# A change to a kernel

A Trainium2 kernel in raw Bass. Each change is traced through the code before it is run; then its result is given, and at the end why.

## The inputs

From the reference program:

~~~python
D_MODEL = 1024
BATCH = 1
SEQ = 1024
DEPTH = 1
DEC_BATCH = 8
DEC_SEQ = 8
PAST_LEN = 512
PAGE_SIZE = 128
D_MIX = D_MODEL
D_SSM = D_MIX // 2
D_ATTN = D_MIX - D_SSM
SSM_GROUP = 16
N_SSM_GROUPS = D_SSM // SSM_GROUP
SSM_STATE = 64
DT_MIN = 1e-3
DT_MAX = 1e-1
HEAD_DIM = 64
N_HEADS = D_ATTN // HEAD_DIM
D_IN = D_SSM + 3 * D_ATTN + N_HEADS
Q_BLOCK = 128
N_EXPERTS = 64
TOP_K = 6
N_EXPERT_GROUPS = 8
TOPK_GROUPS = 4
D_EXPERT = 256
D_SHARED = 256
ROUTED_SCALE = 2.5
MOE_BLOCK = 128
EPS = 1e-6
kernel_name = 'hymba_s5_fox_moe_adaln_step'
~~~

The reference program's inputs, by name, type and shape:

~~~text
x_prompt: float32 [1, 1024, 1024]
x_sample: float32 [8, 8, 1024]
c_prompt: float32 [1, 1024]
c_sample: float32 [8, 1024]
cache_k: float32 [1, 40, 128, 8, 64]
cache_v: float32 [1, 40, 128, 8, 64]
cache_logf: float32 [1, 40, 128, 8]
state_ssm_re: float32 [1, 8, 32, 64]
state_ssm_im: float32 [1, 8, 32, 64]
page_table: int32 [8, 4]
w_ada: float32 [1, 1024, 6144]
b_ada: float32 [1, 6144]
g_norm1: float32 [1, 1024]
w_in: float32 [1, 1024, 2056]
b_fgate: float32 [1, 8]
ssm_lambda_re: float32 [1, 32, 64]
ssm_lambda_im: float32 [1, 32, 64]
ssm_log_step: float32 [1, 32]
ssm_b_re: float32 [1, 32, 64, 16]
ssm_b_im: float32 [1, 32, 64, 16]
ssm_c_re: float32 [1, 32, 16, 64]
ssm_c_im: float32 [1, 32, 16, 64]
ssm_d: float32 [1, 32, 16]
w_glu: float32 [1, 512, 512]
b_glu: float32 [1, 512]
g_ssm_out: float32 [1, 512]
g_attn_out: float32 [1, 512]
w_out: float32 [1, 1024, 1024]
g_norm2: float32 [1, 1024]
w_router: float32 [1, 1024, 64]
router_bias: float32 [1, 64]
w_exp_gate: float32 [1, 64, 1024, 256]
w_exp_up: float32 [1, 64, 1024, 256]
w_exp_down: float32 [1, 64, 256, 1024]
w_sh_gate: float32 [1, 1024, 256]
w_sh_up: float32 [1, 1024, 256]
w_sh_down: float32 [1, 256, 1024]
g_final: float32 [1024]
w_ada_final: float32 [1024, 2048]
b_ada_final: float32 [2048]
~~~

## The kernel

This version passes the check below. Parts that the changes do not touch are left out, as marked.

~~~python
from contextlib import ExitStack
import numpy as np
import concourse.bass as bass
from concourse import mybir
ALU = mybir.AluOpType
ACT = mybir.ActivationFunctionType
F32 = mybir.dt.float32
BF16 = mybir.dt.bfloat16
I32 = mybir.dt.int32
AX = mybir.AxisListType
P = 128
D = 1024
KD = D // P
SEQ = 1024
CH = 8
NC_ = SEQ // CH
NSEQ = 8
NS = NSEQ * CH
T = SEQ + NS
NT = 9
H = 8
DH = 64
DA = H * DH
KA = DA // P
G = 32
GP = G // 2
GI = 16
NST = 64
PAGES = 4
PAGE = 128
PAST = PAGES * PAGE
E = 64
TOPK = 6
TOPG = 4
FE = 256
SCALE_ROUTED = 2.5
EPS = 1e-6
NM = 9
NADG = 4
KPER = 2
NPIECE = 4
NEG = -1e30
MAGIC = 12582912.0
MAXPAIR = (T * TOPK // P + E + 1) // 2
GU_RING = 6
DOWN_RING = 5
MAXBLK = 128
LANE = 32
CAPS = (10, 9, 9, 8, 8, 7) + (6,) * 5 + (5,) * 11 + (4,) * 8 + (3,) * 16 + (2,) * 14 + (1,) * 4
TWO_PI = 2.0 * np.pi
C1 = 6.28125
C2 = TWO_PI - C1
PI_SAFE = 3.1415925
IN_COLS = DA + 3 * DA + H
def rows(t):
    return P if t < 8 else NS
def sorted_rounds():
    left = {m: [r for r in range(E) if CAPS[r] % 4 == m] for m in range(4)}
    items = [[r] for r in left[0]]
    while left[1] and left[3]:
        items.append([left[3].pop(0), left[1].pop()] if CAPS[left[3][0]] > 4 else [left[1].pop(0), left[3].pop()])
    for m in (1, 2):
        while len(left[m]) > 1:
            items.append([left[m].pop(0), left[m].pop()])
    assert not (left[1] + left[2] + left[3]) and sum(CAPS) % 4 == 0
    length = lambda it: -(-sum(CAPS[r] for r in it) // 4)
    last = [it for it in items if len(it) < length(it) and len(it) == 1]
    rest = [it for it in items if it not in last]
    spread = []
    for sign, shift in ((1, 0.2), (-1, 0.7), (0, 0.5)):
        same = [it for it in rest if (length(it) > len(it)) - (length(it) < len(it)) == sign]
        spread += [((i + shift) / len(same), it) for i, it in enumerate(same)]
    order, rounds = [], []
    for it in [it for _, it in sorted(spread)] + last:
        a, cap_a = len(order), CAPS[it[0]]
        order += it
        rounds += [[(0, 4, a, 4 * i)] for i in range(cap_a // 4)]
        if len(it) == 2:
            n, m = cap_a % 4, CAPS[it[1]] % 4
            low, high = (n, a, cap_a - n), (m, a + 1, 0)
            if n < m:
                low, high = high, low
            rounds.append([(0, low[0], *low[1:]), (low[0], n + m, *high[1:])])
            rounds += [[(0, 4, a + 1, m + 4 * i)] for i in range(CAPS[it[1]] // 4)]
    return order, rounds
ORDER, ROUNDS = sorted_rounds()
NR = len(ROUNDS)
LAST_ROUND = [max(b for b, gs in enumerate(ROUNDS) if any(g[2] == k for g in gs)) for k in range(E)]
assert NR % 2 == 0
def col_tiles(b):
    gs = ROUNDS[b]
    if len(gs) == 1 or gs[0][1] == 2 and gs[1][1] == 4:
        return [g[:3] for g in gs]
    return [(lane, lane + 1, g[2]) for g in gs for lane in range(g[0], g[1])]
class Slots:
    def __init__(self, filled, drained):
        self.filled, self.drained = filled, drained
        self.count = [0] * len(filled)
        self.use = {}
    def fill(self, pe, key, s):
        if self.count[s]:
            pe.wait_ge(self.drained[s], self.count[s])
        self.count[s] += 1
        self.use[key] = (s, self.count[s])
    def full(self, ins, key):
        ins.then_inc(self.filled[self.use[key][0]], 1)
    def wait_full(self, eng, key):
        s, n = self.use[key]
        eng.wait_ge(self.filled[s], n)
    def empty(self, ins, key):
        ins.then_inc(self.drained[self.use[key][0]], 1)
    def wait_empty(self, eng, key):
        s, n = self.use[key]
        eng.wait_ge(self.drained[s], n)
def hymba_program(nc, ap, out):
    ctx = ExitStack()
    with ctx:
        def sem(name):
            return ctx.enter_context(nc.semaphore(name))
        arena_t = ctx.enter_context(nc.sbuf_tensor("arena", [P, 48928], F32))
        tail_t = ctx.enter_context(nc.sbuf_tensor("tail", [P, 4280], F32))
        psum = ctx.enter_context(nc.psum_tensor("psum", [P, 8, 512], F32))
        h2_dram = nc.dram_tensor("h2_rows", (T, D), F32, kind="Internal").ap()
        x1_dram = nc.dram_tensor("x1_tiles", (P, NT * D), F32, kind="Internal").ap()
        y_dram = nc.dram_tensor("moe_rows", (2 * (T + P), D), F32, kind="Internal").ap()
        def arena(at, *shape, dt=F32, parts=P):
            n = int(np.prod(shape))
            v = arena_t[0:parts, at:at + (n if dt != BF16 else (n + 1) // 2)]
            if dt != F32:
                v = v.bitcast(dt)
            names = "abcd"[:len(shape)]
            if len(shape) > 1:
                v = v.rearrange(f"p ({' '.join(names)}) -> p {' '.join(names)}", **dict(zip(names[1:], shape[1:])))
            return v
        tail_at = [0]
        def small(*shape, dt=F32, parts=P):
            n = int(np.prod(shape))
            n4 = n if dt != BF16 else (n + 1) // 2
            at = tail_at[0]
            tail_at[0] += n4
            assert tail_at[0] <= 4280, tail_at
            v = tail_t[0:parts, at:at + n4]
            if dt != F32:
                v = v.bitcast(dt)
            names = "abcd"[:len(shape)]
            if len(shape) > 1:
                v = v.rearrange(f"p ({' '.join(names)}) -> p {' '.join(names)}", **dict(zip(names[1:], shape[1:])))
            return v
        slot = [psum[:, 0:2, :].rearrange("p a b -> p (a b)"), psum[:, 2:4, :].rearrange("p a b -> p (a b)")] + [psum[:, b, :] for b in range(4, 8)]
        slots = Slots([sem(f"slot_filled{i}") for i in range(6)], [sem(f"slot_drained{i}") for i in range(6)])
        ident = small(P)
        iota_row = small(P)
        iota_part = small(1)
        ones_col = small(1)
        pack_t = small(100)
        mod_t = small(64, NM)
        a1 = small(KD, NM)
        a2 = small(KD, NM)
        af = small(KD, NM)
        tri = small(P, dt=BF16)
        ones_b = small(P, dt=BF16)
        rstd = small(NT)
        ssq = small(NT)
        x_buf = small(2, D)
        x_buf_at = tail_at[0] - 2 * D
        hT = arena(0, KD, T)
        ada_w = arena(8704, 2, KPER, 4 * 512)
        U = arena(8704, G, NC_ + NSEQ)
        Hp = arena(13056, 2, GP, NC_ + 1)
        w_u = arena(17184, KD, 512)
        S = arena(17184, 2, GP, NC_ + NSEQ)
# ... lines 172 to 179 left out
        BP = arena(25632, 2, GP, 8, GI)
        u8 = arena(25632, G, CH, GI, parts=NSEQ)
        CP = arena(29728, 2, GP, 9, GI)
        BS = arena(34336, GP, 2, 2, NST)
        M = arena(38432, G, P)
# ... lines 185 to 228 left out
        v_new = arena(45600, 2, DA, parts=CH)
        head_mask = arena(47712, DA, parts=NS)
        o_masked = arena(48224, DA, parts=NS)
        lf_pages = x_buf.rearrange("p a b -> p (a b)")[:, 0:256].rearrange("p (j n) -> p j n", j=PAGES)
        lf_s = x_buf.rearrange("p a b -> p (a b)")[0:NS, 256:776]
        c_s = x_buf.rearrange("p a b -> p (a b)")[0:NS, 776:1296]
        sel_seq = x_buf.rearrange("p a b -> p (a b)")[0:NS, 1296:1808].rearrange("p (b n) -> p b n", b=NSEQ)
        sel_row = x_buf.rearrange("p a b -> p (a b)")[0:NS, 1808:1928]
        new_mask = x_buf.rearrange("p a b -> p (a b)")[0:NS, 1928:1936]
        same_tok = x_buf.rearrange("p a b -> p (a b)")[0:NS, 1936:1944]
        s_one = x_buf.rearrange("p a b -> p (a b)")[0:NS, 1944:1952]
        causal = small(P)
        att_one = small(16)
        w_out = arena(21536, KD, D)
        oT = arena(0, KA, T)
        h2T = arena(4352, KD, T)
        x1 = arena(39200, NT, D)
        gate_rows = arena(29728, 2, D)
        h2_tok = arena(31776, 2, D)
        w_router = arena(33824, KD, E)
        a8 = small(2, GP)
        b_fg = small(1, parts=H)
        rstd_y = small(NT)
        pages_t = small(NSEQ * PAGES, parts=1).bitcast(I32)
        y = arena(21536, CH, G, GI)
        y8 = arena(25632, CH, G, GI, parts=NSEQ)
        sq_junk = arena(13056, D)
        fin_out = arena(47648, 2, 2 * P)
        sig = arena(45600, 2, 512)
        lf_b = x_buf.rearrange("p a b -> p (a b)")[0:H, 0:T]
        lf_c = arena(39200, T, parts=H)
        lf_tok = arena(40288, NT * H)
        c_tok = arena(40432, CH * H)
        sq_o = arena(8704, DA)
        sq_x1 = arena(4352, D)
        gate_s = arena(9216, KD, NS)
        fin_s_cols = arena(19456, 3, KD, NS)
        h2_row = arena(0, 2, D)
        sh_gu = arena(13056, KD, 2 * FE)
        sh_d = arena(17152, 2, D)
        gu_ring = arena(4096, GU_RING, 2, KD * FE)
        down_ring = [arena(28672, 2 * D)] + [arena(39200 + 2 * D * i, 2 * D) for i in range(DOWN_RING - 1)]
        x_rows = arena(0, 2, D)
        xTs = arena(2048, 2, KD, P)
        y_buf = arena(31776, 2, D)
        sh_g = arena(33824, 2, FE)
        sh_u = [arena(19200, FE), arena(4096, FE)]
        e_g = sh_g
        h_row = arena(48416, 2, FE)
        scores = arena(34336, NT, E)
        biased = arena(34912, NT, E)
        masked = arena(35488, NT, E)
        sel_f = arena(36064, NT, E)
        rank = arena(36640, NT, E)
        sort8 = arena(37216, NT, 8, 8)
        sel_b = arena(37792, NT, E, dt=BF16)
        g_score = arena(38080, NT, 8)
        g_left = arena(38152, NT, 8)
        top8 = arena(38224, NT, 8)
        cnt = arena(38296, E)
        nblk = arena(38360, E)
        ends = arena(38424, E)
        below = arena(38488, E)
        r_bias = arena(38552, E)
        blk_expert = arena(38616, 1)
        blk_base = arena(38617, 1)
        blk_tmp = arena(38618, 1)
        pad_row = arena(38619, 1)
        denom = arena(38620, NT)
        n_pairs_t = arena(38629, 1, parts=1).bitcast(I32)
        slot_cols = arena(38716, 2, 5)
        slot_v = arena(38636, 3)
        g_idx = arena(38644, 2).bitcast(I32)
        s_idx = arena(38646, 2).bitcast(I32)
        blk_rank = arena(38832, 2, 2, NT)
        tok_cols = arena(38736, 2, NT, 10, dt=BF16)
        onehot = arena(34336, 2, NT, P, dt=BF16)
        xb = x_buf.rearrange("p a b -> p (a b)")
        tok_all = xb[:, 0:1440].bitcast(BF16).rearrange("p (t e c) -> p t e c", t=NT, e=E)
        base_t = xb[:, 1440:1568]
        expert_i = xb[0:1, 1568:1696].bitcast(I32)
        sorted_i = arena(35488, E, parts=1).bitcast(I32)
        cap_row = arena(35552, E)
# ... lines 312 to 330 left out
        CHUNKS = [(0, 512), (512, 1024), (1024, T)]
        ATT = [(i, h) for h in range(H) for i in range(8)]
        N_PACK = 45
        N_PHYS = ap["cache_k"].shape[1]
        GLU_TILES = (range(0, 8), range(8, 9), range(0))
        CB_AT = 3
        def pt_keys(it):
            return range(0, ATT[it][0] + 1, 4)
        def groups_of(q):
            return range(8 * (q // 2) + q % 2, 8 * (q // 2 + 1), 2)
        def y_tile(t):
            return y[:, t].rearrange("p g i -> p (g i)")
        def square_y(act, i):
            n, m = divmod(i, KA)
            c0, c1 = CHUNKS[n]
            act.wait_ge(ys_ready, i + 1)
            if n and m == 0:
                slots.wait_full(act, ("SS", n - 1))
            act.activation(sq[:, m, 0:c1 - c0], ysT[:, m, c0:c1], ACT.Square).then_inc(sq_ready, 1)
# ... lines 350 to 402 left out
        (ones_set, fg_exp, ss_root, smp_pool, gate_ready, rows_stored, o_done, o_sq, x1_ready, x1_sq, xn2_ready, rstd2_ready, h2_ready, scores_ready,
         sh_gu_out, sh_h, ys2_ready, routed, blocks_ready, table_ready, shared_stored, ld_rb, ld_shared, idx_mm, turned, gu_done,
         ht_turned, down_done, onehot_ready, idx_read, xt_copied, h_done, ht_copied, y_act, y_dve, scatter_done, idx_done, g_done,
         rank_step, slot_step, row_step, pool_tick, scattered, routed_done, rows_ready, x2_ready, x2_sq, y_out_ready, pad_scores, cols_ready) = (sem(n) for n in (
# ... lines 407 to 409 left out
            "rank_step slot_step row_step pool_tick scattered routed_done rows_ready x2_ready x2_sq y_out_ready pad_scores cols_ready").split())
        ld_gu = [sem(f"ld_gu{i}") for i in range(GU_RING)]
        ld_down = [sem(f"ld_down{i}") for i in range(DOWN_RING)]
        gathered, stored_h2, stored_ys = ([sem(f"{n}{i}") for i in range(2)] for n in "gathered stored_h2 stored_ys".split())
        ld_y = [sem(f"ld_y{t}") for t in range(NT)]
        steps = {"dve": 0, "act": 0, "pool": 0}
        def dlink(ins):
            steps["dve"] += 1
            ins.then_inc(dve_step, 1)
            nc.vector.wait_ge(dve_step, steps["dve"])
        def alink(ins):
            steps["act"] += 1
            ins.then_inc(act_step, 1)
            nc.scalar.wait_ge(act_step, steps["act"])
        def plink(ins):
            steps["pool"] += 1
            ins.then_inc(pool_step, 1)
            nc.gpsimd.wait_ge(pool_step, steps["pool"])
        def store(eng, dst, src, s=None, n=16):
            if s is None:
                n_stored[0] += 16
                eng.dma_start(dst, src).then_inc(stored, 16)
            else:
                eng.dma_start(dst, src).then_inc(s, 16)
        hT_tile = hT[:, :, 0:SEQ].rearrange("p k (c t) -> p t k c", t=CH)
        def tile_of(buf, t, k=None):
            if t == 8:
                return buf[:, :, SEQ:T] if k is None else buf[:, k, SEQ:T]
            v_ = buf[:, :, 0:SEQ].rearrange("p k (c t) -> p t k c", t=CH)[:, t]
            return v_ if k is None else v_[:, k]
        block = ctx.enter_context(nc.Block())
        @block.tensor
        def _(pe):
# ... lines 443 to 463 left out
            def turn_mod(g):
                slots.wait_empty(pe, ("ADA", g))
                fill(pe, ("ADT", g), 4 + g % 2)
                for i in range(4):
                    ins = pe.transpose(slot[4 + g % 2][:, i * P:(i + 1) * P], mod_row[:, g % 2, i * P:(i + 1) * P], ident)
                full(ins, ("ADT", g))
# ... lines 470 to 501 left out
            def project_u(t):
                slots.wait_empty(pe, ("X", t))
                if t == 0:
                    pe.wait_ge(ld["wu"], 16)
                fill(pe, ("U", t), 2 + t % 2)
                for k in range(KD):
                    ins = pe.matmul(slot[2 + t % 2][0:rows(t), :], tile_of(hT, t, k), w_u[:, k, :], start=(k == 0), stop=(k == KD - 1))
                full(ins, ("U", t))
# ... lines 510 to 561 left out
            def turn_y(t):
                if t == 8:
                    pe.wait_ge(moved, 32 * CH)
                fill(pe, ("YT", t), 2 + t % 2)
                for k in range(KA):
                    src = y_s[:, k * P:(k + 1) * P] if t == 8 else y_tile(t)[:, k * P:(k + 1) * P]
                    ins = pe.transpose(slot[2 + t % 2][:, k * P:k * P + rows(t)], src, ident[0:rows(t), 0:rows(t)])
                full(ins, ("YT", t))
# ... lines 570 to 572 left out
            def sum_squares(n):
                c0, c1 = CHUNKS[n]
                pe.wait_ge(sq_ready, 4 * (n + 1))
                fill(pe, ("SS", n), 5)
                for t in range(c0 // P, (c1 + P - 1) // P):
                    for k in range(KA):
                        ins = pe.matmul(slot[5][0:rows(t), t:t + 1], sq[:, k, t * P - c0:t * P - c0 + rows(t)], ones_col, start=(k == 0), stop=(k == KA - 1))
                full(ins, ("SS", n))
# ... lines 581 to 624 left out
            def spread_sums(h, s_):
                fill(pe, ("CB", h), s_)
                for n in range(2):
                    ins = pe.matmul(slot[s_][:, n * 512:(n + 1) * 512], ident[0:H, h:h + 1].to_broadcast([H, P]), c_row[:, n * 512:(n + 1) * 512], start=True, stop=True)
                full(ins, ("CB", h))
            spread_sums(0, 0)
            slots.wait_empty(pe, ("V", 7))
            def logits(it):
                i, h = ATT[it]
                fill(pe, ("L", it), it % 2)
                for c0 in range(0, (i + 1) * P, 512):
                    c1 = min(c0 + 512, (i + 1) * P)
                    ins = pe.matmul(slot[it % 2][:, c0:c1], qT[:, h, i * P:(i + 1) * P], kT[:, h // 2, c0:c1], start=True, stop=True)
                full(ins, ("L", it))
            def weigh(it):
                i, h = ATT[it]
                fill(pe, ("O", it), 4 + it % 2)
                for j in range(i + 1):
                    if j % 4 == 0:
                        slots.wait_empty(pe, ("PT", it, j))
                    ins = pe.matmul(slot[4 + it % 2][:, 0:DH], pt[:, it % 2, j * P:(j + 1) * P], v[:, j, h * DH:(h + 1) * DH], start=(j == 0), stop=(j == i))
                full(ins, ("O", it))
# ... lines 647 to 668 left out
            def turn_keys(b):
                pe.wait_ge(ld_page[b % 2], 16 * PAGES * (b // 2 + 1))
                for j in range(KA):
                    s_, at = ((1, 0), (1, PAST), (2, 0), (3, 0))[j]
                    if j != 1:
                        fill(pe, ("SK", b, j), s_)
                    for m in range(PAGES):
                        ins = pe.transpose(slot[s_][:, at + m * PAGE:at + (m + 1) * PAGE], kpg[:, b % 2, m, j * P:(j + 1) * P], ident)
                    if j:
                        full(ins, ("SK", b, 0 if j == 1 else j))
            def add_rows(b):
                slots.wait_empty(pe, ("SO", b))
                if b == 0:
                    fill(pe, "SR", 5)
                ins = pe.matmul(slot[5][0:NS, :], sel_row[:, 56 - CH * b:56 - CH * b + NS], o_masked[:, :], start=(b == 0), stop=(b == NSEQ - 1))
                if b < NSEQ - 1:
                    ins.then_inc(smp_om, 1)
                else:
                    full(ins, "SR")
# ... lines 688 to 732 left out
            def project_out(t, half):
                fill(pe, ("W", t, half), half)
                for n in range(2):
                    for k in range(KA):
                        lhs = tile_of(oT, t, k) if half else ysT[:, k, t * P:t * P + rows(t)]
                        ins = pe.matmul(slot[half][0:rows(t), n * 512:(n + 1) * 512], lhs, w_out[:, half * KA + k, n * 512:(n + 1) * 512], start=(k == 0), stop=(k == KA - 1))
                full(ins, ("W", t, half))
# ... lines 740 to 753 left out
            def second_norm(t):
                slots.wait_empty(pe, ("X2", t))
                fill(pe, ("H2", t), 1)
                for k in range(KD):
                    ins = pe.transpose(slot[1][0:rows(t), k * P:(k + 1) * P], h2T[:, k, t * P:t * P + rows(t)], ident)
                full(ins, ("H2", t))
                fill(pe, ("R", t), 4)
                for k in range(KD):
                    ins = pe.matmul(slot[4][0:rows(t), 0:E], h2T[:, k, t * P:t * P + rows(t)], w_router[:, k, :], start=(k == 0), stop=(k == KD - 1))
                full(ins, ("R", t))
            def shared_gate_up(t):
                fill(pe, ("GS", t), 2 + t % 2)
                for k in range(KD):
                    ins = pe.matmul(slot[2 + t % 2][0:rows(t), :], h2T[:, k, t * P:t * P + rows(t)], sh_gu[:, k, :], start=(k == 0), stop=(k == KD - 1))
                full(ins, ("GS", t))
# ... lines 769 to 781 left out
            def shared_down(t):
                pe.wait_ge(sh_h, t + 1)
                fill(pe, ("HS", t), 4)
                for k in range(2):
                    ins = pe.transpose(slot[4][:, k * P:k * P + rows(t)], h_row[0:rows(t), t % 2, k * P:(k + 1) * P], ident[0:rows(t), 0:rows(t)])
                full(ins, ("HS", t))
                slots.wait_empty(pe, ("HS", t))
                fill(pe, ("YS2", t), t % 2)
                for n in range(2):
                    for k in range(2):
                        ins = pe.matmul(slot[t % 2][0:rows(t), n * 512:(n + 1) * 512], hTs[:, k, 0:rows(t)], sh_d[:, k, n * 512:(n + 1) * 512], start=(k == 0), stop=(k == 1))
                full(ins, ("YS2", t))
            for s_ in (idx_mm, turned, gu_done, ht_turned, down_done):
                pe.sem_inc(s_, 2)
            def index(b, par):
                pe.wait_ge(onehot_ready, b + 1)
                pe.wait_ge(idx_read, b + 1)
                n = 10 if isinstance(b, int) and b < NR and len(ROUNDS[b]) == 2 else 5
                for i in range(NT):
                    ins = pe.matmul(slot[5][:, 0:n], onehot[:, par, i, :], tok_cols[:, par, i, 0:n], start=(i == 0), stop=(i == NT - 1))
                ins.then_inc(idx_mm, 1)
# ... lines 803 to 839 left out
            def turn(b, par, gathers):
                pe.wait_ge(gathered[par], gathers * 16)
                pe.wait_ge(xt_copied, b + 1)
                for k in range(KD):
                    ins = pe.transpose(slot[0][:, k * P:(k + 1) * P], x_rows[:, par, k * P:(k + 1) * P], ident)
                ins.then_inc(turned, 1)
            def weights_of(b, par, pair, loaded, n):
                depth = len(loaded)
                if isinstance(b, int) and b < NR:
                    for k in sorted({g[2] for g in ROUNDS[b]}):
                        pe.wait_ge(loaded[k % depth], n * (k // depth + 1))
                    return [(lo * LANE, hi * LANE, k % depth) for lo, hi, k in col_tiles(b)]
                at = (E + par) % depth
                pe.wait_ge(loaded[at], pair * n + n * (len(range(at, E, depth)) + 1))
                return [(0, P, at)]
            def gate_up(b, par, pair=0):
                pe.wait_ge(xt_copied, b + 2)
                pe.wait_ge(h_done, b + 1)
                tiles = weights_of(b, par, pair, ld_gu, 32)
                for k in range(KD):
                    for lo, hi, at in tiles:
                        gu = gu_ring[:, GU_RING - 1 - at, :, k * FE:(k + 1) * FE]
                        ins = pe.matmul(slot[2 + par][lo:hi, :].rearrange("p (u n) -> p u n", u=2), xTs[:, par, k, lo:hi], gu, start=(k == 0), stop=(k == KD - 1))
                ins.then_inc(gu_done, 1)
            def down(b, par, pair=0):
                pe.wait_ge(ht_copied, b + 2)
                pe.wait_ge(y_act, b + 1)
                pe.wait_ge(y_dve, b + 1)
                tiles = weights_of(b, par, pair, ld_down, 16)
                for n in range(2):
                    for k in range(2):
                        for lo, hi, at in tiles:
                            ins = pe.matmul(slot[1][lo:hi, n * 512:(n + 1) * 512], hTs[:, k, lo:hi], down_ring[at][:, k * D + n * 512:k * D + (n + 1) * 512], start=(k == 0), stop=(k == 1))
                ins.then_inc(down_done, 1)
            def turn_h(b, par):
                pe.wait_ge(h_done, b + 3)
                pe.wait_ge(ht_copied, b + 1)
                for k in range(2):
                    ins = pe.transpose(slot[4][:, k * P:(k + 1) * P], h_row[:, par, k * P:(k + 1) * P], ident)
                ins.then_inc(ht_turned, 1)
            def round_(b, par, gathers, pair=0, next_pair=0):
                gate_up(b + 1, 1 - par, next_pair)
                turn(b + 2, par, gathers)
                down(b, par, pair)
                turn_h(b + 1, 1 - par)
                index(b + 4, par)
# ... lines 886 to 909 left out
        def _(dve):
            full, empty = slots.wait_full, slots.empty
            tt, ts, stt, cp = dve.tensor_tensor, dve.tensor_scalar, dve.scalar_tensor_tensor, dve.tensor_copy
            def cmul(dr, di, ar, ai, br, bi, t, sign=1):
                dlink(tt(t, ai, bi, ALU.mult))
                dlink(tt(dr, ar, br, ALU.mult))
                dlink(tt(dr, dr, t, ALU.subtract))
                dlink(tt(t, ar, bi, ALU.mult))
                dlink(tt(di, ai, br, ALU.mult))
                if sign > 0:
                    dlink(tt(di, di, t, ALU.add))
                else:
                    dlink(stt(di, di, -1.0, t, ALU.mult, ALU.subtract))
# ... lines 923 to 989 left out
            def over_i(a, n=GI):
                return a.unsqueeze(2).to_broadcast([P, GP, n])
# ... lines 992 to 1114 left out
            def y_out(t):
                m = rows(t)
                full(dve, ("YT", t))
                empty(cp(yT[:, :, t * P:t * P + m], slot[2 + t % 2].rearrange("p (k c) -> p k c", k=KA)[:, :, 0:m]), ("YT", t))
# ... lines 1119 to 1170 left out
            def one_over_sum(it):
                dve.wait_ge(p_ready, it + 1)
                if it >= 4:
                    slots.wait_empty(dve, ("O", it - 4))
                dve.reciprocal(att_one[:, 4 + it % 4:5 + it % 4], att_one[:, 12 + it % 4:13 + it % 4]).then_inc(recip_ready, 1)
# ... lines 1176 to 1208 left out
            def keys_out(b):
                for j in (2, 3):
                    full(dve, ("SK", b, j))
                    empty(cp(k_ts[:, b % 2, j, :], slot[j]), ("SK", b, j))
# ... lines 1213 to 1254 left out
            for t in range(NT):
# ... lines 1256 to 1262 left out
                dlink(tt(mix, mix, gate_rows[0:m, int(t == 8), :], ALU.mult))
                tt(x1[0:m, t, :], x1[0:m, t, :], mix, ALU.add).then_inc(x1_ready, 1)
            dve.wait_ge(x1_sq, NT)
            dlink(ts(ssq, ssq, 1.0 / D, EPS, ALU.mult, ALU.add))
# ... lines 1267 to 1347 left out
            dlink(ts(release_f, iota_row[0:1, 0:2 * MAXPAIR], float(NR + 1), None, ALU.add))
            for row, depth in ((release_gu, GU_RING), (release_down, DOWN_RING)):
                for q in range(2):
                    ins = dve.memset(release_f[:, q:q + 1], float(LAST_ROUND[E - depth + q] + 3))
# ... lines 1352 to 1388 left out
            def rlink(ins, s_, val):
                ins.then_inc(s_, 1)
                dve.wait_ge(s_, val)
# ... lines 1392 to 1427 left out
            def hidden(b, par):
                dve.wait_ge(g_done, b + 1)
                dve.wait_ge(ht_turned, b + 1)
                by_f = lambda a: a.rearrange("r (p k) -> r p k", k=2)
                tt(h_row[:, par, :].rearrange("r (k p) -> r p k", k=2), by_f(e_g[:, par, :]), by_f(slot[2 + par][:, FE:2 * FE]), ALU.mult).then_inc(h_done, 1)
            def hidden_out(b):
                dve.wait_ge(ht_turned, b + 3)
                dve.wait_ge(down_done, b + 2)
                cp(hTs.rearrange("p k c -> p (k c)"), slot[4][:, 0:2 * P]).then_inc(ht_copied, 1)
            rank_rows(0, 0)
            rank_rows(1, 1)
            slot_index(0, 0)
            slot_index(1, 1)
            rank_rows(2, 0)
            slot_index(2, 0)
            rank_rows(3, 1)
            hidden(0, 0)
            hidden_out(0)
            slot_index(3, 1)
            rank_rows(4, 0)
            dve.wait_ge(shared_stored, 1)
            def round_(b, par, ahead=None):
                at = slice(b, b + 1) if isinstance(b, int) else bass.ds(b, 1)
                mixed = ROUNDS[b][0][1] % 4 if isinstance(b, int) and b < NR else 0
                hidden(b + 1, 1 - par)
                rank_rows(b + 5, 1 - par, ahead)
                dve.wait_ge(scatter_done, b + 1)
                rlink(ts(s_idx[:, par:par + 1], row_all[:, at], row_off[:, mixed:mixed + 1], None, ALU.add), row_step, b + 1)
                dve.wait_ge(down_done, b + 3)
                ts(y_buf[:, par, 512:D], slot[1][:, 512:D], w_all[:, at], None, ALU.mult).then_inc(y_dve, 1)
                hidden_out(b + 1)
                dve.wait_ge(y_act, b + 2)
                slot_index(b + 4, par)
            for b in range(NR):
                round_(b, b % 2, b + 5 - NR if b + 5 >= NR else None)
            with dve.Fori(0, n_pairs) as j:
                for par in range(2):
                    round_(j * 2 + (NR + par), par, j * 2 + (par + 5))
            dve.wait_ge(down_done, n_pairs * 2 + (NR + 2))
            for q, src in enumerate((mod_t[:, 40:48, 1:NM], af[:, :, 1:NM], mod_t[:, 48:56, 1:NM])):
                dlink(cp(fin_s_cols[:, q].rearrange("p k (b s) -> p k b s", b=NSEQ), src.unsqueeze(3).to_broadcast([P, KD, NSEQ, CH])))
            dve.sem_inc(cols_ready, 1)
            dve.wait_ge(rows_ready, 1)
            for t in range(NT + 2):
                if t < NT:
                    m, s_ = rows(t), int(t == 8)
                    dve.wait_ge(ld_y[t], 48)
                    dlink(tt(y_rows[0:m, t, :], y_rows[0:m, t, :], y_rows2[t][0:m, :], ALU.add))
                    dlink(tt(y_rows[0:m, t, :], y_rows[0:m, t, :], fin_rows[0:m, s_, :], ALU.mult))
                    tt(x1[0:m, t, :], x1[0:m, t, :], y_rows[0:m, t, :], ALU.add).then_inc(x2_ready, 1)
                if 1 <= t <= NT:
                    m = rows(t - 1)
                    dve.wait_ge(x2_sq, t)
                    ts(ssq[0:m, t - 1:t], ssq[0:m, t - 1:t], 1.0 / D, EPS, ALU.mult, ALU.add).then_inc(x_var, 1)
                if t >= 2:
                    i = t - 2
                    m, s_ = rows(i), int(i == 8)
                    dve.wait_ge(x_std, NT + 3 + i)
                    dlink(dve.reciprocal(rstd[0:m, i:i + 1], rstd[0:m, i:i + 1]))
                    dlink(stt(x1[0:m, i, :], x1[0:m, i, :], rstd[0:m, i:i + 1], fin_rows[0:m, 2 + s_, :], ALU.mult, ALU.mult))
                    tt(x1[0:m, i, :], x1[0:m, i, :], fin_rows[0:m, 4 + s_, :], ALU.add).then_inc(y_out_ready, 1)
        @block.scalar
        def _(act):
            full, empty = slots.wait_full, slots.empty
            f = act.activation
            act.wait_ge(ld["cond"], 32)
            alink(f(cond_act, cond, ACT.Silu))
            act.sem_inc(cs_ready, 1)
            sv = [s5_small[:, i, :] for i in range(24)]
            r, r2, sn, cs = sv[6:10]
            act.wait_ge(s5_angles, 1)
            alink(f(sn, r, ACT.Sin))
            f(cs, r2, ACT.Sin).then_inc(s5_trig, 1)
            def mod_out(g):
                full(act, ("ADT", g))
                for j in range(4):
                    for i in range(4):
                        c = 16 * g + 4 * j + i
                        last = i == 3 and j == 3
                        ins = f(mod_t[:, c, :], slot[4 + g % 2][:, i * P + 32 * j:i * P + 32 * j + NM], ACT.Identity, bias=pack_t[:, c:c + 1])
                        ins.then_inc(slots.drained[4 + g % 2] if last else act_step, 1)
                        if not last:
                            steps["act"] += 1
                act.wait_ge(slots.drained[4 + g % 2], slots.use[("ADT", g)][1])
                act.sem_inc(mod_done, 1)
            for g in range(NADG):
                full(act, ("ADA", g))
                if g >= 2:
# ... lines 1516 to 1523 left out
            def u_out(t):
                full(act, ("U", t))
                src = slot[2 + t % 2]
                if t < 8:
                    if t == 0:
                        act.wait_ge(toeplitz, 16 * CH)
                    empty(f(u[:, :, t, :], src.rearrange("p (g i) -> p g i", g=G), ACT.Copy), ("U", t))
                else:
                    empty(f(u_s, src[0:NS, :], ACT.Copy), ("U", t))
# ... lines 1533 to 1587 left out
            def spread_out(h):
                full(act, ("CB", h))
                if h >= 2:
                    act.wait_ge(s_ready, 8 * (h - 1))
                empty(f(neg_c[h % 2], slot[slots.use[("CB", h)][0]], ACT.Copy, scale=-1.0), ("CB", h))
            def exponentials(it):
                n = (ATT[it][0] + 1) * P
                act.wait_ge(s_ready, it + 1)
                if it >= 2:
                    full(act, ("PT", it - 2, pt_keys(it - 2)[-1]))
                if it >= 4:
                    act.wait_ge(recip_ready, it - 3)
                f(pr[:, it % 2, 0:n], sc[:, it % 2, 0:n], ACT.Exp, bias=att_one[:, it % 2:it % 2 + 1],
                  accum_out=att_one[:, 12 + it % 4:13 + it % 4]).then_inc(p_ready, 1)
            def attention_out(it):
                i, h = ATT[it]
                full(act, ("O", it))
                act.wait_ge(recip_ready, it + 1)
                empty(f(o_tok[:, i, h * DH:(h + 1) * DH], slot[4 + it % 2][:, 0:DH], ACT.Copy, scale=att_one[:, 4 + it % 4:5 + it % 4]), ("O", it))
# ... lines 1607 to 1620 left out
            def keys_out(b):
                full(act, ("SK", b, 0))
                if b == 0:
                    full(act, ("O", len(ATT) - 1))
                if b >= 2:
                    full(act, ("SL", b - 2))
                empty(f(k_ts[:, b % 2, 0:2, :].rearrange("p k n -> p (k n)"), slot[1], ACT.Copy), ("SK", b, 0))
# ... lines 1628 to 1663 left out
            for t in range(NT):
# ... lines 1665 to 1667 left out
                m = rows(t)
                f(sq_x1[0:m, :], x1[0:m, t, :], ACT.Square, accum_out=ssq[0:m, t:t + 1]).then_inc(x1_sq, 1)
            act.wait_ge(x_var, NT + 2)
            f(rstd, ssq, ACT.Sqrt).then_inc(x_std, 1)
            act.wait_ge(rstd2_ready, 1)
            act.wait_ge(x1_sq, NT)
            def rows_out(t):
                m = rows(t)
                full(act, ("H2", t))
                if t >= 2:
                    act.wait_ge(stored_h2[t % 2], 16 * (t // 2))
                f(h2_row[0:m, t % 2, :].rearrange("r (k p) -> r p k", k=KD), slot[1][0:m, :].rearrange("r (p k) -> r p k", k=KD), ACT.Copy).then_inc(h2_ready, 1)
                act.wait_ge(h2_ready, t + 1)
                act.sem_inc(slots.drained[1], 1)
                full(act, ("R", t))
                empty(f(scores[0:m, t, :], slot[4][0:m, 0:E], ACT.Sigmoid), ("R", t))
            for t in range(NT):
                m = rows(t)
                if t >= 2:
                    full(act, ("X2", t - 2))
                f(h2_tok[0:m, t % 2, :], x1[0:m, t, :], ACT.Copy, scale=rstd[0:m, t:t + 1]).then_inc(xn2_ready, 1)
                if t:
                    rows_out(t - 1)
# ... lines 1691 to 1718 left out
            def rows_turned(b, par):
                act.wait_ge(turned, b + 3)
                act.wait_ge(gu_done, b + 1)
                f(xTs[:, par].rearrange("p k c -> p (k c)"), slot[0], ACT.Copy).then_inc(xt_copied, 1)
            def gate(b, par):
                act.wait_ge(gu_done, b + 3)
                act.wait_ge(h_done, b + 1)
                f(e_g[:, par, :], slot[2 + par][:, 0:FE], ACT.Silu).then_inc(g_done, 1)
# ... lines 1727 to 1730 left out
            def round_(b, par):
                at = slice(b, b + 1) if isinstance(b, int) else bass.ds(b, 1)
                gate(b + 1, 1 - par)
                rows_turned(b + 2, par)
                act.wait_ge(down_done, b + 3)
                act.wait_ge(scatter_done, b + 1)
                act.wait_ge(idx_done, b + 1)
                f(y_buf[:, par, 0:512], slot[1][:, 0:512], ACT.Copy, scale=w_all[:, at]).then_inc(y_act, 1)
# ... lines 1739 to 1751 left out
            for t in range(NT + 1):
                if t < NT:
                    m = rows(t)
                    act.wait_ge(x2_ready, t + 1)
                    if t:
                        act.wait_ge(x2_sq, t)
                    f(sq_junk2[0:m, :], x1[0:m, t, :], ACT.Square, accum_out=ssq[0:m, t:t + 1]).then_inc(x2_sq, 1)
                if t:
                    m = rows(t - 1)
# ... lines 1761 to 1817 left out
            def gather(b, par):
                pool.wait_ge(idx_done, b + 1)
                pool.wait_ge(turned, b + 1)
                pool.sem_inc(pool_tick, 1)
                pool.indirect_dma_start(x_rows[:, par, :], None, h2_dram, bass.IndirectOffsetOnAxis(ap=g_idx[:, par:par + 1], axis=0)).then_inc(gathered[par], 16)
# ... lines 1823 to 1827 left out
            def round_(b, par):
                pool.wait_ge(y_act, b + 2)
                pool.wait_ge(y_dve, b + 2)
                pool.sem_inc(pool_tick, 1)
                pool.indirect_dma_start(y_dram, bass.IndirectOffsetOnAxis(ap=s_idx[:, par:par + 1], axis=0), y_buf[:, par, :], None,
                                        compute_op=ALU.add).then_inc(scattered, 16)
                gather(b + 4, par)
                pool.wait_ge(scattered, (b + 1) * 16)
                pool.sem_inc(scatter_done, 1)
# ... lines 1837 to 1843 left out
        def _(sp):
# ... lines 1845 to 1848 left out
            def load_ada(n):
                g, q = divmod(n, NPIECE)
                if n >= 2:
                    g2, q2 = divmod(n - 2, NPIECE)
                    if q2 == NPIECE - 1:
                        slots.wait_full(sp, ("ADA", g2))
                    else:
                        sp.wait_ge(ada_used, g2 * (NPIECE - 1) + q2 + 1)
                src = ap["w_ada"][0][:, g * 2048:(g + 1) * 2048] if g < 3 else ap["w_ada_final"]
                dma(ada_w[:, n % 2], src.rearrange("(k p) n -> p k n", p=P)[:, q * KPER:(q + 1) * KPER, :]).then_inc(ld_ada[n % 2], 16)
# ... lines 1859 to 1934 left out
            def load_pages(b, dst, src, done):
                for j in range(PAGES):
                    i = b * PAGES + j
                    pg = sp.value_load(pages_t[0:1, i:i + 1], min_val=0, max_val=N_PHYS - 1)
                    dma(dst[:, b % 2, j, :], ap[src][0, bass.ds(pg, 1)].rearrange("a p h d -> (a p) (h d)")).then_inc(done[b % 2], 16)
            for b in range(NSEQ):
                if b >= 2:
                    slots.wait_full(sp, ("SK", b - 2, 3))
                load_pages(b, kpg, "cache_k", ld_page)
                if b >= 2:
                    slots.wait_full(sp, ("SO", b - 2))
                if b == 0:
                    sp.wait_ge(stored_k[0], 16 * 5)
                    sp.wait_ge(stored_k[1], 16 * 4)
                dma(v_new[:, b % 2, :], v[b * CH:(b + 1) * CH, 8, :]).then_inc(ld_vnew[b % 2], 16)
                load_pages(b, vpg, "cache_v", ld_vpage)
                if 3 <= b < 7:
                    if b == 3:
                        sp.wait_ge(smp_q, 1)
                    k0 = 2 * (b - 3)
                    dma(w_out[:, k0:k0 + 2, :], ap["w_out"][0].rearrange("(k p) n -> p k n", p=P)[:, k0:k0 + 2, :]).then_inc(ld["wout"], 16)
            slots.wait_full(sp, ("SL", 7))
            slots.wait_full(sp, ("SO", 7))
            sp.wait_ge(stored, n_stored[0])
            dma(w_router, ap["w_router"][0].rearrange("(k p) n -> p k n", p=P)).then_inc(ld["router"], 16)
            slots.wait_full(sp, "SR")
            dma(x1[:, 0:8, :], ap["x_prompt"][0].rearrange("(c t) d -> c t d", t=CH)).then_inc(ld_res, 16)
            dma(x1[0:NS, 8, :], ap["x_sample"].rearrange("b s d -> (b s) d")).then_inc(ld_res, 16)
            slots.wait_full(sp, ("OT", 8))
            slots.wait_full(sp, ("OT", 7))
            dma(sh_gu[:, :, 0:FE], ap["w_sh_gate"][0].rearrange("(k p) n -> p k n", p=P)).then_inc(ld_shared, 16)
            dma(sh_gu[:, :, FE:], ap["w_sh_up"][0].rearrange("(k p) n -> p k n", p=P)).then_inc(ld_shared, 16)
            dma(sh_d, ap["w_sh_down"][0].rearrange("(k p) n -> p k n", p=P)).then_inc(ld_shared, 16)
            slots.wait_full(sp, ("W", NT - 1, 1))
            dma(r_bias, ap["router_bias"].to_broadcast([P, E])).then_inc(ld_rb, 16)
            for t in range(NT):
                sp.wait_ge(h2_ready, t + 1)
                store(sp, h2_dram[t * P:t * P + rows(t), :], h2_row[0:rows(t), t % 2, :], stored_h2[t % 2])
            sp.wait_ge(stored_h2[0], 80)
            sp.wait_ge(stored_h2[1], 64)
            sp.sem_inc(rows_stored, 1)
            dma(x1_dram[:, 0:8 * D], x1[:, 0:8, :].rearrange("p t d -> p (t d)")).then_inc(stored_h2[0], 16)
            dma(x1_dram[0:NS, 8 * D:], x1[0:NS, 8, :]).then_inc(stored_h2[0], 16)
            sp.wait_ge(routed, 1)
            dma(y_dram[T:, :].rearrange("(a p) d -> p a d", p=E), y_zero[0:E, :].unsqueeze(1).to_broadcast([E, (T + 2 * P) // E, D])).then_inc(stored_h2[1], 16)
            for t in range(NT - 1):
                sp.wait_ge(ys2_ready, t + 1)
                store(sp, y_dram[t * P:t * P + rows(t), :], y_buf[0:rows(t), t % 2, :], stored_ys[t % 2])
            eg = ap["w_exp_gate"][0].rearrange("e (p k) n -> e p (k n)", p=P)
            eu = ap["w_exp_up"][0].rearrange("e (p k) n -> e p (k n)", p=P)
            ed = ap["w_exp_down"][0].rearrange("e (p k) n -> e p (k n)", p=P)
            def load_gu(e, q):
                for i, w_e in enumerate((eg, eu)):
                    dma(gu_ring[:, GU_RING - 1 - q, i, :], w_e[bass.ds(e, 1)].rearrange("a p n -> (a p) n")).then_inc(ld_gu[q], 16)
            def load_down(e, q):
                dma(down_ring[q], ed[bass.ds(e, 1)].rearrange("a p n -> (a p) n")).then_inc(ld_down[q], 16)
            def gu_sorted(k):
                e = sp.value_load(sorted_i[0:1, ORDER[k]:ORDER[k] + 1], min_val=0, max_val=E - 1)
                if k >= GU_RING:
                    sp.wait_ge(gu_done, 3 + LAST_ROUND[k - GU_RING])
                load_gu(e, k % GU_RING)
                return e
            def down_sorted(k, e):
                if k >= DOWN_RING:
                    sp.wait_ge(down_done, 3 + LAST_ROUND[k - DOWN_RING])
                load_down(e, k % DOWN_RING)
            sp.wait_ge(table_ready, 1)
            slots.wait_full(sp, ("W", NT - 1, 1))
            e_before = gu_sorted(0)
            e_now = gu_sorted(1)
            down_sorted(0, e_before)
            t = NT - 1
            sp.wait_ge(ys2_ready, NT)
            store(sp, y_dram[t * P:t * P + rows(t), :], y_buf[0:rows(t), t % 2, :], stored_ys[t % 2])
            sp.wait_ge(xn2_ready, NT)
            sp.wait_ge(stored_h2[0], 112)
            for k in range(2, GU_RING):
                e_before, e_now = e_now, gu_sorted(k)
                down_sorted(k - 1, e_before)
            sp.wait_ge(stored_ys[0], 80)
            sp.wait_ge(stored_ys[1], 64)
            sp.wait_ge(stored_h2[1], 80)
            sp.sem_inc(shared_stored, 1)
            for k in range(GU_RING, E):
                e_before, e_now = e_now, gu_sorted(k)
                down_sorted(k - 1, e_before)
            down_sorted(E - 1, e_now)
            sp.wait_ge(table_ready, 4)
            n_pairs = sp.value_load(n_pairs_t[0:1, 0:1], min_val=1, max_val=MAXPAIR)
            with sp.Fori(0, n_pairs) as j:
                for q in range(2):
                    e = sp.value_load(expert_i[0:1, bass.ds(j * 2 + q, 1)], min_val=0, max_val=E - 1)
                    release = sp.value_load(release_gu[0:1, bass.ds(j * 2 + q, 1)], min_val=3, max_val=NR + MAXBLK)
                    sp.wait_ge(gu_done, release)
                    load_gu(e, (E + q) % GU_RING)
                    release = sp.value_load(release_down[0:1, bass.ds(j * 2 + q, 1)], min_val=3, max_val=NR + MAXBLK)
                    sp.wait_ge(down_done, release)
                    load_down(e, (E + q) % DOWN_RING)
            sp.wait_ge(down_done, n_pairs * 2 + (NR + 1))
            sp.sem_inc(ld_gu[E % GU_RING], 32)
            sp.wait_ge(routed_done, 1)
            for t in range(NT):
                dma(y_rows[0:rows(t), t, :], y_dram[t * P:t * P + rows(t), :]).then_inc(ld_y[t], 16)
                dma(x1[0:rows(t), t, :], x1_dram[0:rows(t), t * D:(t + 1) * D]).then_inc(ld_y[t], 16)
                dma(y_rows2[t][0:rows(t), :], y_dram[T + P + t * P:T + P + t * P + rows(t), :]).then_inc(ld_y[t], 16)
            for t in range(NT):
                sp.wait_ge(y_out_ready, t + 1)
                dst = out["y_prompt"][0].rearrange("(c t) d -> t c d", t=CH)[t] if t < 8 else out["y_sample"].rearrange("b s d -> (b s) d")
                store(sp, dst, x1[0:rows(t), t, :])
            sp.wait_ge(stored, n_stored[0])
            sp.wait_ge(stored_k[0], 80)
            sp.wait_ge(stored_k[1], 64)
_INS = ['x_prompt', 'x_sample', 'c_prompt', 'c_sample', 'cache_k', 'cache_v', 'cache_logf', 'state_ssm_re', 'state_ssm_im', 'page_table',
        'w_ada', 'b_ada', 'g_norm1', 'w_in', 'b_fgate', 'ssm_lambda_re', 'ssm_lambda_im', 'ssm_log_step', 'ssm_b_re', 'ssm_b_im',
        'ssm_c_re', 'ssm_c_im', 'ssm_d', 'w_glu', 'b_glu', 'g_ssm_out', 'g_attn_out', 'w_out', 'g_norm2', 'w_router', 'router_bias',
        'w_exp_gate', 'w_exp_up', 'w_exp_down', 'w_sh_gate', 'w_sh_up', 'w_sh_down', 'g_final', 'w_ada_final', 'b_ada_final']
_OUTS = [('y_prompt', (1, SEQ, D)), ('y_sample', (NSEQ, CH, D)),
         ('k_prompt', (1, 1, SEQ, H, DH)), ('v_prompt', (1, 1, SEQ, H, DH)), ('logf_prompt', (1, 1, SEQ, H)),
         ('ssm_re_prompt', (1, 1, G, NST)), ('ssm_im_prompt', (1, 1, G, NST)),
         ('k_sample', (1, NSEQ, CH, H, DH)), ('v_sample', (1, NSEQ, CH, H, DH)), ('logf_sample', (1, NSEQ, CH, H)),
         ('ssm_re_sample', (1, NSEQ, G, NST)), ('ssm_im_sample', (1, NSEQ, G, NST))]
def kernel(**inputs):
    import numpy as _np
    import concourse.bacc as _bacc
    from concourse import mybir as _mybir
    from concourse.bass_utils import run_bass_kernel_spmd as _run
    nc = _bacc.Bacc("TRN2", target_bir_lowering=False, num_devices=1)
    arrays, ap, out = {}, {}, {}
    for name in _INS:
        a = _np.ascontiguousarray(inputs[name])
        arrays[f"in_{name}"] = a
        ap[name] = nc.dram_tensor(f"in_{name}", a.shape, _mybir.dt.from_np(a.dtype), kind="ExternalInput").ap()
    for name, shape in _OUTS:
        out[name] = nc.dram_tensor(f"out_{name}", shape, _mybir.dt.float32, kind="ExternalOutput").ap()
    hymba_program(nc, ap, out)
    r = _run(nc, [arrays], core_ids=[0])
    return tuple(r.results[0][f"out_{name}"] for name, _ in _OUTS)
~~~

## The check

Each version is built for the chip and then run in the instruction-level simulator with its race detector on. The run must end, and the outputs must be finite and agree with the reference within bounds. A version can fail by a data race, a semaphore race, a deadlock, NaN or inf, wrong values, a read of memory that it has not written, or a refusal by the build. The simulator fills memory that was never written with NaN and refuses most reads of bytes that still belong to an earlier tile.

## Change 1, to the kernel above

~~~diff
--- before.py
+++ after.py
@@ -42,8 +42,8 @@
 NEG = -1e30
 MAGIC = 12582912.0
 MAXPAIR = (T * TOPK // P + E + 1) // 2
-GU_RING = 6
-DOWN_RING = 5
+GU_RING = 5
+DOWN_RING = 3
 MAXBLK = 128
 LANE = 32
 CAPS = (10, 9, 9, 8, 8, 7) + (6,) * 5 + (5,) * 11 + (4,) * 8 + (3,) * 16 + (2,) * 14 + (1,) * 4
@@ -121,7 +121,6 @@
         tail_t = ctx.enter_context(nc.sbuf_tensor("tail", [P, 4280], F32))
         psum = ctx.enter_context(nc.psum_tensor("psum", [P, 8, 512], F32))
         h2_dram = nc.dram_tensor("h2_rows", (T, D), F32, kind="Internal").ap()
-        x1_dram = nc.dram_tensor("x1_tiles", (P, NT * D), F32, kind="Internal").ap()
         y_dram = nc.dram_tensor("moe_rows", (2 * (T + P), D), F32, kind="Internal").ap()
         def arena(at, *shape, dt=F32, parts=P):
             n = int(np.prod(shape))
@@ -267,7 +266,7 @@
         sh_gu = arena(13056, KD, 2 * FE)
         sh_d = arena(17152, 2, D)
         gu_ring = arena(4096, GU_RING, 2, KD * FE)
-        down_ring = [arena(28672, 2 * D)] + [arena(39200 + 2 * D * i, 2 * D) for i in range(DOWN_RING - 1)]
+        down_ring = [arena(4096 + 2 * D * (11 + i), 2 * D) for i in (1, 0)] + [arena(4096 + 2 * D * 10, 2 * D)]
         x_rows = arena(0, 2, D)
         xTs = arena(2048, 2, KD, P)
         y_buf = arena(31776, 2, D)
@@ -1471,7 +1470,7 @@
             for t in range(NT + 2):
                 if t < NT:
                     m, s_ = rows(t), int(t == 8)
-                    dve.wait_ge(ld_y[t], 48)
+                    dve.wait_ge(ld_y[t], 32)
                     dlink(tt(y_rows[0:m, t, :], y_rows[0:m, t, :], y_rows2[t][0:m, :], ALU.add))
                     dlink(tt(y_rows[0:m, t, :], y_rows[0:m, t, :], fin_rows[0:m, s_, :], ALU.mult))
                     tt(x1[0:m, t, :], x1[0:m, t, :], y_rows[0:m, t, :], ALU.add).then_inc(x2_ready, 1)
@@ -1973,8 +1972,6 @@
             sp.wait_ge(stored_h2[0], 80)
             sp.wait_ge(stored_h2[1], 64)
             sp.sem_inc(rows_stored, 1)
-            dma(x1_dram[:, 0:8 * D], x1[:, 0:8, :].rearrange("p t d -> p (t d)")).then_inc(stored_h2[0], 16)
-            dma(x1_dram[0:NS, 8 * D:], x1[0:NS, 8, :]).then_inc(stored_h2[0], 16)
             sp.wait_ge(routed, 1)
             dma(y_dram[T:, :].rearrange("(a p) d -> p a d", p=E), y_zero[0:E, :].unsqueeze(1).to_broadcast([E, (T + 2 * P) // E, D])).then_inc(stored_h2[1], 16)
             for t in range(NT - 1):
@@ -2007,7 +2004,6 @@
             sp.wait_ge(ys2_ready, NT)
             store(sp, y_dram[t * P:t * P + rows(t), :], y_buf[0:rows(t), t % 2, :], stored_ys[t % 2])
             sp.wait_ge(xn2_ready, NT)
-            sp.wait_ge(stored_h2[0], 112)
             for k in range(2, GU_RING):
                 e_before, e_now = e_now, gu_sorted(k)
                 down_sorted(k - 1, e_before)
@@ -2035,7 +2031,6 @@
             sp.wait_ge(routed_done, 1)
             for t in range(NT):
                 dma(y_rows[0:rows(t), t, :], y_dram[t * P:t * P + rows(t), :]).then_inc(ld_y[t], 16)
-                dma(x1[0:rows(t), t, :], x1_dram[0:rows(t), t * D:(t + 1) * D]).then_inc(ld_y[t], 16)
                 dma(y_rows2[t][0:rows(t), :], y_dram[T + P + t * P:T + P + t * P + rows(t), :]).then_inc(ld_y[t], 16)
             for t in range(NT):
                 sp.wait_ge(y_out_ready, t + 1)
~~~

### Trace

1. The diff, hunk by hunk.
 - `GU_RING = 5`, `DOWN_RING = 3`: sizes of `ld_gu` and `ld_down`, every `k % GU_RING` and `k % DOWN_RING`, the release rows, and the trip count of `for k in range(2, GU_RING)`.
 - `x1_dram` is gone, with its two stores, the wait `stored_h2[0] >= 112` and the reload.
 - `down_ring` moves from 28672 and 39200 onward to three places above the gate/up ring.
 - `ld_y[t]` is awaited at 32 instead of 48.
 - `gu_ring` is unchanged as text, but its length and its reversed index `GU_RING - 1 - at` shift every slot.

2. Addresses, in fp32 words. One gate/up slot is 2*8*256 = 4096. The ring covers 4096 to 24576.
 - Slot 0 is index 4: 20480–24576. Slot 1 is index 3: 16384–20480. Slot 2: 12288–16384. Slot 3: 8192–12288. Slot 4: 4096–8192.
 - Before, slot 0 was 24576–28672 and slot 1 was 20480–24576.
 - Down slot 0: 4096+2048*12 = 28672–30720, as before. Slot 1: 26624–28672. Slot 2: 24576–26624.
 - No two slots overlap, and `y_buf` begins at 31776. The rings fit.

3. Does x1 survive the experts without its copy? `x1` is 39200–48416. The old down slots 1 to 4 lay at 39200–47392 and forced the spill. The new ones end at 30720, and `h_row` starts at 48416. The tail addition on DVE reads values that DVE itself wrote. Nothing printed writes x1 in between.

4. Do the `ld_y` counts match? Each tile now has two DMAs, `y_rows` and `y_rows2[t]`, giving 16+16 = 32. `ld_y[t]` is one semaphore per tile, so 32 means both are complete. The Trainium skill's DMA page says only the full count shows the data has landed, and 32 is the full count of both.

5. Does the removed 112 wait matter elsewhere? `stored_h2[0]` now ends at 80: five row stores for tiles 0, 2, 4, 6, 8. The printed waits are at 80 and below. `stored_h2[1]` gets 64 plus the zero fill's 16, which is 80 and is still waited for.

6. Can the shorter down ring block SP before `shared_stored`? The initial loop runs k = 2, 3, 4 and calls `down_sorted(1)`, `down_sorted(2)`, `down_sorted(3)`. The last now meets `k >= DOWN_RING` and waits `down_done >= 3 + LAST_ROUND[0]`, ahead of `sp.sem_inc(shared_stored, 1)`. DVE holds at `dve.wait_ge(shared_stored, 1)` before its first `round_`.
 - The order must be computed. Single items of cap 4 have key (i+0.5)/20, first 0.025 for `[22]`. Items longer than their count start at 0.2/5 = 0.04 for `[1, 45]`. Short ones start at 0.07 for `[60, 32]`. So ORDER begins 22, 1, 45, 60, 32, 23.
 - Expert 22 has cap 4, one round, so LAST_ROUND[0] = 0 and the wait is 3. PE seeds `down_done` with 2, so only `down(0)` must finish.
 - `down(0)` needs `ht_copied >= 2`; DVE's `hidden_out(0)` comes before its shared wait. It needs `y_act >= 1` and `y_dve >= 1`; POOL's wait of b+2 for scatter 0 fits a seed of 1 (seeds are in left-out lines). Its weight is down slot 0, already issued. `gate_up(1)` ahead of it uses position 1, also issued.
 - `down(1)` would need `y_dve >= 2` and so the DVE round, but it is not required here. No cycle appears in the printed lines.

7. Steady state. `[1, 45]` has caps 9 and 3: rounds 1, 2 and a mixed round 3, so LAST_ROUND[1] = LAST_ROUND[2] = 3. `down_sorted(4)` waits 6, meaning `down(3)`, preceded on PE by `gate_up(4)` with positions 3 and 4, both loaded by then. A middle k: `down_sorted(k)` waits for position k-3's last round b, and round b+1 uses at most positions up to k; `gu_sorted(k+1)` was issued before it. No cycle follows.

8. Run-time tail. E = 64: 64 % 5 = 4, 65 % 5 = 0, 64 % 3 = 1, 65 % 3 = 2. `weights_of` for par 0 of gate/up counts `len(range(4, 64, 5)) + 1` = 13 loads, pair 0; SP gives 12 sorted plus one. The look-ahead past the last pair is met by `sp.sem_inc(ld_gu[E % GU_RING], 32)`, again slot 4. Release columns 0 and 1 use `LAST_ROUND[E - depth + q] + 3`, the previous user of the same slot. Later columns give NR+1+2j+q, which is round NR+2(j-1)+q complete. Agreement throughout.

9. Who owns the bytes of the early loads? SP's order is: stores for t = 0 to 7, each after `ys2_ready >= t + 1`; then `table_ready >= 1`; then W full; then `gu_sorted(0)`, `gu_sorted(1)`, `down_sorted(0)`; only then `sp.wait_ge(ys2_ready, NT)`.
 - Slot 0 at 20480–24576 touches `w_out` (21536–29728), closed by the W wait. Down slot 0 keeps its address.
 - Slot 1 at 16384–20480 is new for an early load. `sh_gu` is 13056–17152, `sh_d` is 17152–19200, `sh_u[0]` is 19200–19456. The load covers all of `sh_d` and `sh_u[0]` and the end of `sh_gu`.
 - At that point `ys2_ready` is known to be only 8. `shared_down(8)` still has `pe.matmul(..., sh_d[:, k, n * 512:(n + 1) * 512], ...)` to read, and tile 8 is even, so it would use `sh_u[0]`.

10. Does another wait cover it? `gu_sorted(1)` has no wait since 1 < GU_RING. W full precedes the shared expert. `table_ready` is raised in left-out lines; if its producer followed tile 8's shared output, it would order the load. The place of `ys2_ready >= NT` after these loads suggests the table may arrive before tile 8 is finished, and no printed line ties the two. In the old map both early slots lay at 20480 and above, clear of `sh_d`, so that late wait sufficed.

11. Slots 2 to 4 and down slots 1 and 2 come after `ys2_ready >= NT`, when `h2T`, `sh_gu` and `sh_d` have been used.

12. Weighing. The x1 removal, counts, release values and early down wait hold. The likely failure is the unordered DMA into 16384–20480 against PE's reads of `sh_d` for the last shared tile, which the race detector would report before any wrong value is compared. The doubt left is whether the unseen producer of `table_ready` already follows tile 8. The forecast is a data race.

Verdict before the run: it fails with a data race (chance of passing: 27 in 100).

### Result

The version failed with a data race.

~~~text
RaceCondition: Single-core race (core 0)
READ(arena) without proper synchronization with prior op WRITE(arena) that updates ld_gu1 to 16, but this READ only waited on ld_gu1 >= 0. The prior op is SDMA packets on HWDGE queue of SP (qSPDynamicHW) engines 0,1,2,3,4,5,6,7,8,9,10,11,12,13,14,15 (#271 on engine 0).
Prior Instruction I-19604 :  SP DMACopy out=[dt.float32@arena_set+16384:[[48928, 128], [1, 2048]], R64[SP_bcreg0_lo:SP_bcreg0_hi]] in=[dt.float32@in_w_exp_gate_set:R[SP_tmp_19602][[2048, 128], [1, 2048]], R64[SP_bcreg0_lo:SP_bcreg0_hi]] queue=qSPDynamicHW mode=Copy oob_is_err=True cce_op=AluOpType.bypass single_packet=False ant_dge_precooked=True  update:S[ld_gu1]+=16
Current Instruction I-3740 :  PE Matmult wait:S[slot_drained0]>=96 out=[dt.float32@psum_set:[[4096, 64], [1, 512]]] in=[dt.float32@arena_set+17152:[[48928, 128], [1, 512]], dt.float32@tail_set+2992:[[4280, 128], [1, 64]]] start_tensor_calc=True stop_tensor_calc=False tile_size=(128, 64) tile_position=(0, 0) 
~~~

## Trying a fix

Step 9 found this. The prior write is gate half 16384–18432 of `gu_sorted(1)`; the current PE read at 17152 is `sh_d`, and the matmul's other operand has 64 columns, tile 8. Ring slot 1 moved there through `GU_RING = 5`. Its load has to follow `ys2_ready >= NT`; slot 0 and down slot 0 may stay early.

~~~diff
--- before.py
+++ after.py
@@ -1999,5 +1999,4 @@
             slots.wait_full(sp, ("W", NT - 1, 1))
             e_before = gu_sorted(0)
-            e_now = gu_sorted(1)
             down_sorted(0, e_before)
             t = NT - 1
@@ -2005,4 +2004,5 @@
             store(sp, y_dram[t * P:t * P + rows(t), :], y_buf[0:rows(t), t % 2, :], stored_ys[t % 2])
             sp.wait_ge(xn2_ready, NT)
+            e_now = gu_sorted(1)
             for k in range(2, GU_RING):
                 e_before, e_now = e_now, gu_sorted(k)
~~~

The load of 16384–20480 now follows both waits, as the load of those bytes did in the passing kernel, where they were slot 2. The counts of `ld_gu[1]` are unchanged. Tile 8's shared output needs only shared weights, so the later load should close no cycle. What remains is the wait in `down_sorted(3)` ahead of `shared_stored`, and left-out lines that the race may have hidden. Chance of passing: 83 in 100.

The patched version passed the check.

The run confirms that the race on `sh_d` is gone and that no second fault stood behind it in the simulator; the patched version was not run on a chip. The patch cures the fault: `gu_sorted(1)` now follows the signal that tile 8's shared output is done. The lines that raise `ys2_ready` are left out, so that this signal comes after the reads of `sh_d` rests on its use and on the passing run. It gives up the overlap of that one load with tile 8's shared work. The two hunks, which take the call out and put it back later, were tested together.

## Why change 1 failed

The rule comes from the code and the message: a load into reused bytes must follow a signal raised after the last reader of those bytes, where that reader is an instruction of another engine. In the passing kernel the second early slot lay clear of `sh_d`, and the W wait protected `w_out` there.

A chip is exposed as well: the Trainium skill's overview says engines synchronise only through semaphores and calls unsynced access a real hazard. Whether the load lands early enough there is not run.

The trace in hindsight. Step 9 decided the case, and it holds.

Step 10 rested on left-out lines, the producer of `table_ready`, and said so. The message settles that doubt: whatever raises it does not order the load after tile 8's matmul. Step 9's use of `sh_u[0]` for tile 8 is a guess from parity; no message names that buffer. Step 6 miscounts the order. There are 25 items whose length equals their count, 3 longer and 7 shorter, so the first keys are 0.5/25 = 0.02 for `[22]`, 1.5/25 = 0.06 for `[23]` and 0.2/3, about 0.067, for `[1, 45]`, and `ORDER` begins 22, 23, 1, 45. `LAST_ROUND[0]` is still 0, so the wait of 3 in `down_sorted(3)` is right. Step 7 takes over the wrong order: `[1, 45]` has rounds 2, 3 and a mixed round 4, so `LAST_ROUND[1]` is 1 and `LAST_ROUND[2]` and `LAST_ROUND[3]` are 4. `down_sorted(4)` therefore waits for 4, which is `down(1)`, and the `gate_up(2)` ahead of it uses position 2. Its general argument for a middle k does not depend on these numbers. The early `down_done` wait of step 6, before `shared_stored`, stays in the patched version, so in the simulator it does not deadlock. The dropped x1 copy and the counts of steps 3, 4, 5 and 8 stand there too.

To carry over. When a ring over reused memory is shortened and indexed from its end, recompute the address of every slot loaded before the last wait for the old tenant. A wait placed after those loads protects only the slots that follow it.
